# A change to a kernel

A Trainium2 kernel in Tile. Each change is traced through the code before it is run; then its result is given, and at the end why.

## The inputs

From the reference program:

~~~python
D_MODEL = 2048
BATCH = 1
SEQ = 128
DEPTH = 1
DEC_BATCH = 1
DEC_SEQ = 256
PAST_LEN = 128
GRID_W = 64
CHUNK = 128
EPS = 1e-6
M_HEADS = 4
M_DK = 256
M_DV = 256
M_WIDTH = M_HEADS * M_DV
R_HEADS = 8
R_DK = 128
R_DV = 128
R_WIDTH = R_HEADS * R_DV
ROPE_BASE = 10000.0
ROPE_FREQS = R_DK // 4
S_HEADS = 16
S_P = 64
S_GROUPS = 2
S_N = 128
S_WIDTH = S_HEADS * S_P
CONV_W = 4
CONV_CH = S_WIDTH + 2 * S_GROUPS * S_N
D_FF = 4 * D_MODEL
N_BRANCH = 3
IN_SIZES = (M_HEADS * M_DK, M_HEADS * M_DK, M_WIDTH, M_WIDTH, 2 * M_HEADS, 2 * M_HEADS,
            R_HEADS * R_DK, R_HEADS * R_DK, R_WIDTH, R_WIDTH,
            S_WIDTH, CONV_CH, 2 * S_HEADS,
            N_BRANCH * D_MODEL)
IN_COLS = sum(IN_SIZES)
kernel_name = "hybrid_mlstm_retnet_ssd_diffusion_step"
_first_inputs = setup_inputs
_narrow_inputs = setup_inputs
~~~

The reference program's inputs, by name, type and shape:

~~~text
x_prompt: float32 [1, 128, 2048]
x_sample: float32 [1, 256, 2048]
c: float32 [1, 2048]
state_mlstm_C: float32 [1, 1, 2, 4, 256, 256]
state_mlstm_n: float32 [1, 1, 2, 4, 256]
state_mlstm_m: float32 [1, 1, 2, 4]
state_ret: float32 [1, 1, 2, 8, 128, 128]
state_ssd: float32 [1, 1, 2, 16, 64, 128]
c_ctx: float32 [2048]
w_mod: float32 [1, 2048, 12288]
b_mod: float32 [1, 12288]
norm_mix_g: float32 [1, 2048]
norm_mlp_g: float32 [1, 2048]
w_in: float32 [1, 2048, 16944]
m_igate_b: float32 [1, 2, 4]
m_fgate_b: float32 [1, 2, 4]
m_norm_g: float32 [1, 1024]
r_decay: float32 [1, 2, 8]
r_norm_g: float32 [1, 1024]
s_conv_w: float32 [1, 4, 1536]
s_conv_b: float32 [1, 1536]
s_dt_bias: float32 [1, 2, 16]
s_a_log: float32 [1, 2, 16]
s_d: float32 [1, 16]
s_norm_g: float32 [1, 1024]
w_br_m: float32 [1, 1024, 2048]
w_br_r: float32 [1, 1024, 2048]
w_br_s: float32 [1, 1024, 2048]
w_out: float32 [1, 2048, 2048]
w_ff1: float32 [1, 2048, 8192]
w_ff2: float32 [1, 8192, 2048]
final_norm_g: float32 [2048]
~~~

## The kernel

This version passes the check below. Parts that the changes do not touch are left out, as marked.

~~~python
from collections import deque
from contextlib import ExitStack
import concourse.bass as bass
import concourse.tile as tile
from concourse import mybir
from concourse._compat import with_exitstack
F32 = mybir.dt.float32
F32R = mybir.dt.float32r
AF = mybir.ActivationFunctionType
ALU = mybir.AluOpType
PSUM = bass.MemoryType.PSUM
DRAM = bass.MemoryType.DRAM
D = 2048
T = 384
KT = D // 128
DFF = 8192
EPS = 1e-6
MQ, MK, MV, MO, MI = 0, 1024, 2048, 3072, 4096
RQ, RK, RV, RG = 4112, 5136, 6160, 7184
SZ, SX, SDT, GL = 8208, 9232, 10768, 10800
# ... lines 21 to 37 stand in the diff
                norm_mlp_g, w_in, m_igate_b, m_fgate_b, m_norm_g, r_decay, r_norm_g, s_conv_w, s_conv_b,
                s_dt_bias, s_a_log, s_d, s_norm_g, w_br_m, w_br_r, w_br_s, w_out, w_ff1, w_ff2,
# ... lines 40 to 46 stand in the diff
            kw = {"space": space} if space is not None else {"side": side, "reuse_waits": "tile"}
            self.p = self.st.enter_context(tc.tile_pool(name=name, bufs=1, **kw))
        def __call__(self, shape, name, bufs=1, tag=None, dt=F32):
            return self.p.tile(shape, dt, name=name, tag=tag or name, bufs=bufs)
        def close(self):
            self.st.close()
    psum = Pool("psum", space=PSUM)
    dram = Pool("dram", space=DRAM)
    cst = Pool("cst")
    strm = Pool("strm")
    hp = Pool("hp")
    P = {}
    def bank(name="sb"):
# ... lines 60 to 67 stand in the diff
        act.activation(out=out, in_=in_, func=AF.Copy, **kw)
    def tt(eng, out, a, b, op):
        eng.tensor_tensor(out=out, in0=a, in1=b, op=op)
    def bcast(ap, axis, n):
        u = ap.unsqueeze(axis)
        s = list(u.shape)
        s[axis] = n
        return u.to_broadcast(s)
    def mm(out, l, r, start=True, stop=True):
        pe.matmul(out, l, r, start=start, stop=stop)
    def tp(out, in_):
# ... lines 79 to 125 stand in the diff
            b.evac(b.ps)
            b.ps = None
            if b.post:
                b.post()
        pend_evac.clear()
    def later(n, fn):
        delayed.append([n, fn])
    def run_delayed(everything=False):
        cur = delayed[:]
        delayed.clear()
        for e in cur:
            e[0] -= 1
            if e[0] <= 0 or everything:
                e[1]()
            else:
                delayed.append(e)
    def bg_steps(n):
        while n and bg:
# ... lines 144 to 146 left out
            except StopIteration:
                bg.popleft()
    def drain():
# ... lines 150 to 156 stand in the diff
            if k0 == 0 and blk.sync:
                flush_evac()
# ... lines 159 to 165 stand in the diff
                if k0 == 0:
                    blk.ps = [gbank(), gbank()] + ([bank()] if blk.kind == "B5" else [])
                    if blk.kind == "B2":
                        mm(blk.ps[0], zcol, zero, True, False)
                for kk in range(uk):
                    k = k0 + kk
                    ah, al = blk.operand(k)
                    first, last = k == 0, k == blk.kt - 1
# ... lines 174 to 179 left out
                    else:
                        for t_ in range(3):
# ... lines 182 to 184 left out
                            else:
                                o = blk.ps[t_ // 2][:, 256 * (t_ % 2):256 * (t_ % 2) + 256]
                                st = first and t_ == 2
                            mm(o, ah[:, ts_], wh[:, kk], st, False)
# ... lines 189 to 196 stand in the diff
        flush_evac()
    cp = cst([128, CWID], "cp")
    def K(n):
        o, s = CW[n]
        return cp[:, o:o + s]
    ident, ones = K("ident"), K("ones")
    start = Pool("start", "right")
    xt = start([128, 3, D], "xt")
# ... lines 205 to 230 stand in the diff
    lg = cst([128, 16], "lg")
    sdv = cst([128, 16], "sdv")
    pool.memset(biasv, 0.0)
    pool.memset(alog, 0.0)
# ... lines 235 to 249 stand in the diff
    zcol = cs[0:1].bitcast(mybir.dt.bfloat16).rearrange("p k (m e) -> p (k m) e", e=8)[:, :, 4]
    pt = bank()
    tp(pt[:, 0:32], crow)
# ... lines 253 to 258 left out
    gmix, gmlp, b_sh, b_sc = (vec[:, 16 * i:16 * i + 16] for i in range(4))
    dve.tensor_scalar(out=b_sc, in0=b_sc, scalar1=1.0, scalar2=None, op0=ALU.add)
    gm, gr, gs = vec[:, 64:72], vec[:, 72:80], vec[:, 80:88]
# ... lines 262 to 268 stand in the diff
        dve.tensor_copy(out=vec[:, 64:164], in_=p[:, 0:100])
    scr_mod = dram([2, 2, D], "scr_mod")
    macc = cst([128, 2, 512], "macc")
# ... lines 272 to 308 stand in the diff
                dve.tensor_copy(out=shF[:, kk], in_=pv)
            else:
                dve.scalar_tensor_tensor(out=scF[:, kk], in0=pv, scalar=1.0, in1=bcast(gmlp[:, kk], 2, 2),
# ... lines 312 to 322 stand in the diff
    graw = start([128, KT, 48], "graw")
    scr_g = dram([3 * KT, 128, T], "scr_g")
# ... lines 325 to 383 stand in the diff
            t = start([128, T], "ht", bufs=2)
            for v, a, b in GRP:
                if k % 2:
                    act.activation(out=t[:, a:b], in_=p[:, a:b], func=AF.Identity, scale=scA[:, k, v:v + 1],
                                   bias=shA[:, k, v:v + 1])
                else:
                    dve.tensor_scalar(out=t[:, a:b], in0=p[:, a:b], scalar1=scA[:, k, v:v + 1],
# ... lines 391 to 452 stand in the diff
        pool.memset(gl_.bitcast(F32), 0.0)
        gv = graw[:, 8 * hf:8 * hf + 8]
        for lo_, n, w, o in ((0, 4, 4, 0), (16, 2, 16, 16)):
            src = gv[:, :, lo_:lo_ + n * w].rearrange("p k (a b) -> p k a b", a=n)
            dh = gh.rearrange("p k (a b) -> p k a b", b=32)[:, :, 0:n, o:o + w]
# ... lines 458 to 478 stand in the diff
        az = Pm([128, T], "az", bufs=2, tag="W")
        u, zp = (Pm([128, T], n, bufs=2, tag="sg") for n in ("u", "zp"))
        p, s = (Pm([128, T], n, bufs=2, tag="qs") for n in ("p_", "s_"))
        s2 = Pm([128, T], "s2")
        dve.scalar_tensor_tensor(out=az, in0=z, scalar=-1.0, in1=z, op0=ALU.mult, op1=ALU.max)
        dve.tensor_scalar(out=zp, in0=z, scalar1=K("sgn"), scalar2=0.0, op0=ALU.mult, op1=ALU.max)
# ... lines 485 to 501 left out
        act.copy(out=sh, in_=spl[64:128])
        yield
        av = Pm([64, 1], "av")
        mmv, dmv, dmm = K("mm")[0:64], K("dm")[0:64], K("dmm")[0:64]
        dve.scalar_tensor_tensor(out=av, in0=alog, scalar=-1.0, in1=dmv, op0=ALU.mult, op1=ALU.mult)
        y = u[0:64]
        dve.tensor_scalar(out=y, in0=spl[0:64], scalar1=av, scalar2=None, op0=ALU.mult)
# ... lines 509 to 514 stand in the diff
        yT = Pm([128, 192], "yT")
        dve.tensor_copy(out=yT, in_=yp[:, 0:192])
        yield
        cp_ = bank()
        for c_ in range(3):
# ... lines 520 to 522 left out
        act.copy(out=CS, in_=cp_[0:64, 0:T])
        yield
        R1, M = p[0:64], s[0:64]
        dve.tensor_scalar(out=R1, in0=z[0:64], scalar1=mmv, scalar2=None, op0=ALU.mult)
        dve.scalar_tensor_tensor(out=R1, in0=CS, scalar=dmm, in1=R1, op0=ALU.mult, op1=ALU.add)
        for c_ in range(3):
# ... lines 529 to 564 left out
        sp.dma_start(out=scr[0], in_=TT)
        sp.dma_start(out=scr[1], in_=E)
        sp.dma_start(out=scr[2], in_=CS)
        sp.dma_start(out=scr3, in_=e3[:, 0:3])
# ... lines 569 to 579 left out
        for q, src in enumerate((R1, Q2, Q3)):
# ... lines 581 to 589 left out
            else:
                dve.tensor_copy(out=colC, in_=pv)
                for d in range(2):
                    act.activation(out=colC[:, :, 32 * d:32 * d + 16], in_=colC[:, :, 32 * d:32 * d + 16], func=AF.Exp)
        yield
        tt(dve, wdt, colB, colC, ALU.mult)
# ... lines 596 to 602 stand in the diff
            t = Pm([128, 2, T], "qT", bufs=2)
            for i in range(2):
                act.copy(out=t[:, i], in_=ps[i][:, 0:T])
            heads[h] = {"q": t}
        return f
    def m_evac_k(h):
        def f(ps):
            t = Pm([128, 2, T], "kT", bufs=2)
            for i in range(2):
                dve.tensor_scalar(out=t[:, i], in0=ps[i][:, 0:T], scalar1=0.0625, scalar2=None, op0=ALU.mult)
            heads[h]["k"] = t
        return f
    def m_evac_v(h):
        def f(ps):
            t = Pm([128, 3, 258], "v1", bufs=2)
            pool.memset(t[:, :, 256:258], 1.0)
            act.copy(out=t[:, 0:2, 0:256], in_=r3(ps[0], 2))
            dve.tensor_copy(out=t[:, 2, 0:256], in_=ps[1][:, 0:256])
            heads[h]["v"] = t
            bg.append(m_scan(h))
        return f
    def m_scan(h):
# ... lines 625 to 637 left out
        for c_ in range(3):
# ... lines 639 to 642 left out
        act.copy(out=ktok[:, 2], in_=b1[:, 0:256])
        yield
        sT = bank()
        for c_ in range(3):
# ... lines 647 to 691 left out
        sq = Pm([128, 4], "sq", bufs=2)
        for c_ in range(3):
# ... lines 694 to 703 left out
            for d in range(2):
# ... lines 705 to 712 left out
                else:
                    dve.scalar_tensor_tensor(out=hb[:, c_], in0=p_[:, 0:256], scalar=r, in1=hb[:, c_],
                                             op0=ALU.mult, op1=ALU.add)
# ... lines 716 to 722 stand in the diff
        for t in range(2):
            p_ = bank()
# ... lines 725 to 729 left out
    def m_evac_o(h):
        def f(ps):
            for i in range(2):
                sg = Pm([128, T], "sg", bufs=2)
# ... lines 734 to 744 stand in the diff
    def m_end():
        p_ = bank()
        tp(p_[0:16, 0:128], nTt)
# ... lines 748 to 759 left out
    for h in range(4):
        strip(W, MO + 256 * h, KT, h_op, m_evac_o(h), pre=drain if h == 3 else None, post=m_end if h == 3 else None)
# ... lines 762 to 860 left out
        for c_ in range(3):
# ... lines 862 to 867 left out
        p_ = bank()
        cb = bank()
        for c_ in range(3):
# ... lines 871 to 922 left out
        def f(ps):
            Ps, y_s = P["s"], P["y_s"]
            if j == 0:
                SS["sqs"] = Ps([128, T], "sqs", tag="xc")
            sqs = SS["sqs"]
            for i in range(2):
                ct = 2 * j + i
                sz = Ps([128, T], "sz", bufs=2, tag="xp")
                act.activation(out=sz, in_=ps[i][:, 0:T], func=AF.Silu)
                tt(pool, y_s[:, ct], y_s[:, ct], sz, ALU.mult)
                s2 = Ps([128, T], "s2_", bufs=2, tag="ac")
                act.activation(out=sqs if ct == 0 else s2, in_=y_s[:, ct], func=AF.Square)
                if ct:
                    tt(pool, sqs, sqs, s2, ALU.add)
                pool.tensor_scalar(out=y_s[:, ct], in0=y_s[:, ct], scalar1=gs[:, ct:ct + 1], scalar2=None, op0=ALU.mult)
        return f
    def s_end():
        p_ = bank()
        mm(p_[:, 0:T], ones, SS["sqs"])
        run_delayed(True)
# ... lines 943 to 955 stand in the diff
        strip(W, SX + 256 * j, KT, h_op, s_conv(j))
    ahead = set((1, j) for j in range(8))
    def gate_ahead(b, j, pool_, tag):
        def f(ps):
            for i in range(2):
                sg = P[pool_]([128, T], "ga_", bufs=2, tag=tag)
                act.activation(out=sg, in_=ps[i][:, 0:T], func=AF.Sigmoid)
# ... lines 963 to 968 stand in the diff
        strip(W, SZ + 256 * j, KT, h_op, s_evac_z(j), pre=drain if j == 3 else None, post=(lambda: bg.append(s_end())) if j == 3 else None)
    RR = {}
    def r_begin():
# ... lines 972 to 975 left out
        for d in range(2):
            act.activation(out=RR["wk"][:, 8 * d:8 * d + 8], in_=lg[:, 8 * d:8 * d + 8], func=AF.Exp,
                           scale=K("wkp")[:, d:d + 1])
# ... lines 979 to 981 left out
    def r_evac_qk(p, which):
        def f(ps):
            Pr = P["r"]
            t = Pr([128, 3, 256], which + "tok", bufs=2)
            src = r_tok(ps)
            act.activation(out=t[:, 0], in_=src[0], func=AF.Copy, scale=1.0 if which == "q" else 128.0 ** -0.5)
            for c_ in (1, 2):
                cos, sin = (K(n + which)[:, 64 * c_ - 64:64 * c_] for n in ("cos", "sin"))
                t1, t2 = Pr([128, 4, 64], "rt1"), Pr([128, 4, 64], "rt2")
# ... lines 991 to 1000 left out
        def f(ps):
            t = P["r"]([128, 3, 256], "vtok", bufs=2)
            src = r_tok(ps)
            for c_ in range(3):
                act.copy(out=t[:, c_], in_=src[c_])
            heads[p]["v"] = t
            bg.append(r_scan(p))
        return f
    def r_scan(p):
        Pr = P["r"]
        Hd = heads.pop(p)
        qt, kt, v = Hd["q"], Hd["k"], Hd["v"]
# ... lines 1013 to 1018 left out
        for hh in range(2):
# ... lines 1020 to 1073 left out
            act.copy(out=o[:, hh], in_=op[:, 0:T])
            yield
            jk = Pr([128, T], "jk", tag="sg", bufs=2)
# ... lines 1077 to 1083 stand in the diff
        yield
# ... lines 1085 to 1098 left out
        def f(ps):
            for i in range(2):
                sg = P["r"]([128, T], "sg", bufs=2)
                act.activation(out=sg, in_=ps[i][:, 0:T], func=AF.Silu)
                tt(pool, sg, sg, RR[2 * p + i], ALU.mult)
                y_split(2 * p + i, sg)
        return f
    def r_end():
        run_delayed(True)
        P["r"].close()
        P["g"] = Pool("pg", "right")
# ... lines 1110 to 1115 stand in the diff
        strip(W, RV + 256 * p, KT, h_op, r_evac_v(p), "B2")
    for p in range(4):
        strip(W, RG + 256 * p, KT, h_op, r_evac_g(p), pre=drain if p == 3 else None, post=r_end if p == 3 else None)
# ... lines 1119 to 1121 left out
    seq = [(1, j) for j in range(8)] + [(0, j) for j in (4, 5, 6, 7, 0, 1, 2, 3)] + [(2, j) for j in range(8)]
# ... lines 1123 to 1129 left out
        def f(ps):
            sg = GG[n] = P["g"]([128, 2, T], "sg", bufs=3)
            for i in range(2):
                act.activation(out=sg[:, i], in_=ps[i][:, 0:T], func=AF.Sigmoid)
        return f
    def b_evac(n):
        def f(ps):
            b, j = seq[n]
            mg, sg = P["mg"], GG.pop(n)
            for i in range(2):
                k = 2 * j + i
                if b == 2:
                    tt(pool, sg[:, i], sg[:, i], P["Rs"], ALU.mult)
                if b == 1:
                    tt(dve, mg[:, k], ps[i][:, 0:T], sg[:, i], ALU.mult)
                else:
                    tt(dve, sg[:, i], ps[i][:, 0:T], sg[:, i], ALU.mult)
                    tt(pool, mg[:, k], mg[:, k], sg[:, i], ALU.add)
            g_load(n + 2)
# ... lines 1149 to 1169 left out
    def merged_end():
        mg_split(14)
        mg_split(15)
        P["g"].close()
# ... lines 1174 to 1185 stand in the diff
        for i in range(3):
            sp.dma_start(out=x2[:, i], in_=xsrc[i])
        P["o"] = Pool("po", "right")
# ... lines 1189 to 1198 left out
        def f(ps):
            x2, ga = P["x2"], P["ga"]
            q = slice(512 * n, 512 * n + 512)
            if n == 3:
                act.activation(out=P["r2"], in_=P["r2"], func=AF.Sqrt)
            for i in range(3):
                t = P["o"]([128, 512], "to", bufs=3)
                tt(dve, t, ps[i], ga[:, min(i, 1), q], ALU.mult)
                tt(dve if n == 3 else pool, x2[:, i, q], x2[:, i, q], t, ALU.add)
                act.activation(out=t, in_=x2[:, i, q], func=AF.Square, accum_out=P["sso"][:, i, n:n + 1])
            if n < 3:
                bg.append(x2_turn(n))
        return f
    def turn(k):
        p_ = bank()
# ... lines 1214 to 1217 left out
    def x2_turn(n):
        for k in range(4 * n, 4 * n + 4):
            yield
            turn(k)
    def norm2():
# ... lines 1223 to 1229 stand in the diff
            dve.tensor_scalar(out=dg[:, i], in0=ident, scalar1=r[:, i:i + 1], scalar2=None, op0=ALU.mult)
        for k in (12, 13):
            turn(k)
        p_ = bank()
# ... lines 1234 to 1238 left out
        hi = P["h2i"] = P["h2"]([128, KT, T], "h2i", dt=F32R)
        lo = P["h2l"] = P["h2"]([128, KT, T], "h2l", dt=F32R)
# ... lines 1241 to 1248 left out
                turn(14 + k)
# ... lines 1250 to 1257 stand in the diff
        P["rf"] = P["f"]([128, 3], "rf")
# ... lines 1259 to 1264 stand in the diff
        return P["ahi"][:, k], P["alo"][:, k]
    def f1_evac(j):
# ... lines 1267 to 1273 stand in the diff
                tt(dve, P["alo"][:, k], t, P["ahi"][:, k].bitcast(F32), ALU.subtract)
        return f
    def f2_evac(fc, n):
        def f(ps):
            x2 = P["x2"]
            q = slice(512 * n, 512 * n + 512)
# ... lines 1280 to 1286 stand in the diff
                    act.activation(out=t, in_=x2[:, i, q], func=AF.Square, accum_out=P["ssf"][:, i, n:n + 1])
                    if n < 3:
                        tt(pool, x2[:, i, q], x2[:, i, q], P["fg"][:, q], ALU.mult)
        return f
    def h2_end():
        P["h2"].close()
# ... lines 1293 to 1308 stand in the diff
        if i == 1:
            rnd(x2[:, i, 0:1536], x2[:, i, 0:1536], scale=r[:, i:i + 1])
# ... lines 1311 to 1335 left out
    cp = np.zeros((128, CWID), f)
# ... lines 1337 to 1351 left out
    pos = np.arange(256)
# ... lines 1353 to 1368 left out
def kernel(**inputs):
# ... lines 1370 to 1376 left out
    for name in ["cpack"] + _INS:
        a = _constants() if name == "cpack" else _np.ascontiguousarray(inputs[name])
        arrays[f"in_{name}_dram"] = a
        args.append(nc.dram_tensor(f"in_{name}_dram", a.shape, _mybir.dt.from_np(a.dtype), kind="ExternalInput").ap())
    for i, (shape, dtype) in enumerate(_OUTS):
        dt = _mybir.dt.from_np(_np.dtype(dtype))
        args.append(nc.dram_tensor(f"out_{i}_dram", shape, dt, kind="ExternalOutput").ap())
# ... lines 1384 to 1388 left out
~~~

## The check

Each version is built for the chip and then run in the instruction-level simulator with its race detector on. The run must end, and the outputs must be finite and agree with the reference within bounds. A version can fail by a data race, a semaphore race, a deadlock, NaN or inf, wrong values, a read of memory that it has not written, or a refusal by the build. The simulator fills memory that was never written with NaN and refuses most reads of bytes that still belong to an earlier tile. Tile gives a tile its slot at its first write; tiles of one tag take their slots in the order in which the code first writes them, while other ready work may be reordered; a deadlock over slots is found when the kernel is built. The race detector takes semaphore waits and drains, with what follows from them, as order. Queue order serves between TensorE's matmuls and transposes, except in the row-tile case below; on another engine it does not order a compute instruction's write after an earlier compute instruction's read, whatever the distance. It also counts as data races, when nothing orders them, two engines on one PSUM bank and 32-partition quadrant, reads included; two matmuls from different row tiles of one tiling mode into one bank and quadrant; and two Pool instructions in which different Q7 cores both read or both write the same 16 partitions, the cores being counted from each operand's start partition. A wait on an engine's compute instruction covers its earlier compute instructions. Most reads of SBUF or PSUM bytes last written under another tensor's name are refused, padding included.

## Change 1, to the kernel above

~~~diff
--- before.py
+++ after.py
@@ -21,17 +21,16 @@
 GRP = ((0, 0, 128), (1, 128, 384))
 CW = {}
 CWID = 0
-for _n, _s in (("ident", 128), ("triU", 128), ("triL", 128), ("relF", 128), ("relB", 128),
-               ("bigF", 128), ("bigB", 128), ("pqF", 128), ("pqB", 128),
-               ("cosq", 128), ("sinq", 128), ("cosk", 128), ("sink", 128), ("ones", 128),
-               ("wkp", 2), ("sel2", 2), ("mm", 1), ("dm", 1), ("dmm", 1), ("sgn", 1), ("eps", 1)):
+for _n, _s in (("ident", 128), ("wkp", 2), ("sel2", 2), ("mm", 1), ("dm", 1), ("dmm", 1), ("sgn", 1), ("eps", 2),
+               ("triU", 128), ("triL", 128), ("relF", 128), ("relB", 128), ("bigF", 128), ("bigB", 128),
+               ("pqF", 128), ("pqB", 128), ("cosq", 128), ("sinq", 128), ("cosk", 128), ("sink", 128), ("ones", 128)):
     CW[_n] = (CWID, _s)
     CWID += _s
-CWID += CWID % 2
+CW0 = CW["triU"][0]
 class Block:
     def __init__(self, kind, operand, evac, kt, post=None, pre=None, sync=False):
         self.kind, self.operand, self.evac, self.kt = kind, operand, evac, kt
-        self.post, self.pre, self.sync, self.ps = post, pre, sync, None
+        self.post, self.pre, self.sync, self.ps, self.pops = post, pre, sync, None, 0
 @with_exitstack
 def hybrid_step(ctx: ExitStack, tc: tile.TileContext, cpack, x_prompt, x_sample, c, state_mlstm_C,
                 state_mlstm_n, state_mlstm_m, state_ret, state_ssd, c_ctx, w_mod, b_mod, norm_mix_g,
@@ -40,7 +39,7 @@
                 final_norm_g, y_prompt, y_sample, new_C, new_n, new_m, new_ret, new_ssd):
     nc = tc.nc
     act, dve, pool, pe, sp = nc.scalar, nc.vector, nc.gpsimd, nc.tensor, nc.sync
-    RAWB, SPB = 3, 3
+    RAWB, SPB = 6, 3
     class Pool:
         def __init__(self, name, side="left", space=None):
             self.st = ExitStack()
@@ -60,8 +59,8 @@
         return psum([128, 512], name, bufs=3, tag="s")
     def gbank(name="gb"):
         return psum([128, 512], name, bufs=4, tag="g")
-    def raw_tile(name="raw"):
-        return strm([128, 2048], name, bufs=RAWB, tag="raw")
+    def raw_tile():
+        return strm([128, 1024], "raw", bufs=RAWB)
     def r3(ap, a):
         return ap.rearrange("p (a b) -> p a b", a=a)
     def rnd(out, in_, **kw):
@@ -79,47 +78,53 @@
         n = in_.shape[0]
         pe.transpose(out, in_, ident[0:n, 0:n])
     raw_list, unit_list = [], []
-    raws, splits = {}, {}
+    raws, splits, done = {}, {}, set()
     pos = {"raw": 0, "split": 0, "used": 0}
     pend_evac, bg, delayed = [], deque(), []
-    tune = {"bg": 1, "mods": False, "due": 0}
+    tune = {"bg": 1, "rate": 0.0, "due": 0.0, "pops": 3}
     mods = deque()
     def strip(w, c0, kt, operand, evac, kind="A", row0=0, post=None, pre=None, sync=False):
-        nk, ncol, uk = (4, 512, 2) if kind == "B5" else (8, 256, 4)
+        uk, ncol = (2, 512) if kind == "B5" else (4, 256)
         blk = Block(kind, operand, evac, kt, post, pre, sync)
-        for r in range(kt // nk):
-            a = row0 + r * nk * 128
-            src = w[a:a + nk * 128, c0:c0 + ncol].rearrange("(k p) f -> p k f", p=128)
-            raw_list.append((src, nk))
-            for u in range(nk // uk):
-                unit_list.append((blk, len(raw_list) - 1, u, r * nk + u * uk, uk))
-            tune["due"] += nk // uk
-            if mods and tune["mods"] and tune["due"] >= 4:
-                tune["due"] = 0
+        blk.pops = tune["pops"]
+        for k0 in range(0, kt, uk):
+            a = row0 + k0 * 128
+            raw_list.append((w[a:a + uk * 128, c0:c0 + ncol].rearrange("(k p) f -> p k f", p=128), uk))
+            unit_list.append((blk, len(raw_list) - 1, k0, uk))
+            tune["due"] += tune["rate"]
+            if mods and tune["due"] >= 1:
                 m = mods.popleft()
-                raw_list.append((mod_src(*m), 4))
-                unit_list.append((Block("M", m, None, KT), len(raw_list) - 1, 0, 0, 1))
-    def emit_raws(n=None):
-        while pos["raw"] < (len(raw_list) if n is None else n) and (n or pos["raw"] - pos["used"] < RAWB):
+                tune["due"] -= 3 if m[2] == 7 else 1
+                raw_list.append((mod_src(*m), 2))
+                unit_list.append((Block("M", m, None, KT), len(raw_list) - 1, 0, 1))
+    def raw_done(i):
+        done.add(i)
+        while pos["used"] in done:
+            done.discard(pos["used"])
+            pos["used"] += 1
+    def emit_raws():
+        while pos["raw"] < min(len(raw_list), pos["used"] + RAWB):
             src, nk = raw_list[pos["raw"]]
             t = raw_tile()
-            sp.dma_start(out=r3(t, nk) if nk else t, in_=src)
+            sp.dma_start(out=r3(t, nk), in_=src)
             raws[pos["raw"]] = t
             pos["raw"] += 1
     def emit_splits(n):
         while pos["split"] < min(n, len(unit_list)):
             i = pos["split"]
-            blk, ri, u, k0, uk = unit_list[i]
-            emit_raws(ri + 1)
+            blk, ri, k0, uk = unit_list[i]
+            emit_raws()
+            while ri not in raws:
+                pop_mods(1)
+                emit_raws()
             if blk.kind != "M":
-                s = raws[ri][:, 1024 * u:1024 * u + 1024]
+                s = raws.pop(ri)
                 hi = strm([128, 1024], "whi", bufs=SPB, dt=F32R)
                 lo = strm([128, 1024], "wlo", bufs=SPB, dt=F32R)
                 rnd(hi, s)
                 tt(dve, lo, s, hi.bitcast(F32), ALU.subtract)
                 splits[i] = (r3(hi, uk), r3(lo, uk))
-                if u == 1:
-                    pos["used"] += 1
+                raw_done(ri)
             pos["split"] += 1
     def flush_evac():
         for b in pend_evac:
@@ -150,7 +155,7 @@
         while bg:
             bg_steps(1)
     def run_units():
-        for i, (blk, ri, u, k0, uk) in enumerate(unit_list):
+        for i, (blk, ri, k0, uk) in enumerate(unit_list):
             emit_splits(i + SPB)
             emit_raws()
             run_delayed()
@@ -159,7 +164,7 @@
             if k0 == 0 and blk.pre:
                 blk.pre()
             if blk.kind == "M":
-                mod_tile(*blk.operand, raws.pop(ri))
+                mod_tile(*blk.operand, raws.pop(ri), ri)
                 continue
             else:
                 wh, wl = splits.pop(i)
@@ -189,8 +194,7 @@
                             mm(o, ah[:, ts_], wl[:, kk], False, False)
                             mm(o, al[:, ts_], wh[:, kk], False, last and (t_ > 0 or blk.kind == "B5"))
             bg_steps(tune["bg"])
-            for _ in range(min(3, len(dq))):
-                dq.popleft()()
+            pop_mods(blk.pops)
             flush_evac()
             if k0 + uk == blk.kt:
                 pend_evac.append(blk)
@@ -205,26 +209,15 @@
     xsrc = [x_prompt[0], x_sample[0, 0:128], x_sample[0, 128:256]]
     crow = start([32, 128], "crow")
     vr1 = start([64, 128], "vr1")
-    vr2 = start([84, 128], "vr2")
-    vr3 = start([16, 128], "vr3")
     def rows(v):
         return v.rearrange("(a b) -> a b", b=128)
     sp.dma_start(out=crow[0:16], in_=rows(c_ctx))
     sp.dma_start(out=crow[16:32], in_=rows(c[0]))
-    sp.dma_start(out=cp, in_=cpack)
+    sp.dma_start(out=cp[:, 0:CW0], in_=cpack[:, 0:CW0])
     for i in range(3):
         sp.dma_start(out=xt[:, i], in_=xsrc[i])
     for o, v in ((0, norm_mix_g[0]), (16, norm_mlp_g[0]), (32, b_mod[0, 0:D]), (48, b_mod[0, D:2 * D])):
         sp.dma_start(out=vr1[o:o + 16], in_=rows(v))
-    def load_vectors():
-        for o, n, v in ((0, 8, m_norm_g[0]), (8, 8, r_norm_g[0]), (16, 8, s_norm_g[0]), (72, 12, s_conv_b[0])):
-            sp.dma_start(out=vr2[o:o + n], in_=rows(v))
-        for w in range(4):
-            sp.dma_start(out=vr2[24 + 12 * w:36 + 12 * w], in_=rows(s_conv_w[0, w]))
-        for d in range(2):
-            for h in range(4):
-                o = d * 8 + h * 2
-                sp.dma_start(out=vr3[o:o + 2], in_=rows(state_mlstm_n[0, 0, d, h]))
     biasv = cst([128, 1], "biasv")
     alog = cst([64, 1], "alog")
     m0 = cst([64, 1], "m0")
@@ -235,15 +228,9 @@
     pool.memset(m0, 0.0)
     def colv(v):
         return v.rearrange("(a b) -> a b", b=1)
-    def load_small():
-        for d in range(2):
-            sp.dma_start(out=biasv[32 * d:32 * d + 4], in_=colv(m_igate_b[0, d]))
-            sp.dma_start(out=biasv[64 + 32 * d:68 + 32 * d], in_=colv(m_fgate_b[0, d]))
-            sp.dma_start(out=biasv[32 * d + 16:32 * d + 32], in_=colv(s_dt_bias[0, d]))
-            sp.dma_start(out=alog[32 * d + 16:32 * d + 32], in_=colv(s_a_log[0, d]))
-            sp.dma_start(out=m0[32 * d:32 * d + 4], in_=colv(state_mlstm_m[0, 0, d]))
-            sp.dma_start(out=lg[:, 8 * d:8 * d + 8], in_=r_decay[0, d].partition_broadcast(128))
-        sp.dma_start(out=sdv, in_=s_d[0].partition_broadcast(128))
+    later_loads = deque()
+    def load_later(dst, src):
+        later_loads.append(lambda: sp.dma_start(out=dst, in_=src))
     cs = cst([128, KT, 32], "cs")
     pool.memset(cs, 0.0)
     zero = cs[0:1].bitcast(mybir.dt.bfloat16)[:, :, 32:64]
@@ -262,7 +249,7 @@
     convw = vec[:, 88:136].rearrange("p (w t) -> p w t", w=4)
     convb = vec[:, 136:148]
     n0T = vec[:, 148:164]
-    def take_vectors():
+    def take_vectors(vr2, vr3):
         p = bank()
         tp(p[:, 0:84], vr2)
         tp(p[:, 84:100], vr3)
@@ -272,37 +259,32 @@
     dq = deque()
     def mod_src(m, q, r):
         o = m * D + 512 * q
-        return w_mod[0, 512 * r:512 * r + 512, o:o + 512].rearrange("(k p) f -> p k f", p=128)
-    def mod_tile(m, q, r, t):
-        t = r3(t, 4)
-        if r == 0:
-            bm = mod_tile.bm = cst([64, 512], "bm")
-            o = m * D + 512 * q
-            sp.dma_start(out=bm[0:1], in_=b_mod[0:1, o:o + 512])
+        return w_mod[0, 256 * r:256 * r + 256, o:o + 512].rearrange("(k p) f -> p k f", p=128)
+    def mod_init(m, q):
+        o = m * D + 512 * q
+        for v in range(2):
+            sp.dma_start(out=macc[0:1, v], in_=b_mod[0:1, o:o + 512])
+    def mod_begin():
+        if quarters:
+            m, q = quarters.popleft()
+            dq.extendleft((None, lambda: mod_init(m, q), None, lambda: pool.memset(macc, 0.0), None, None))
+    def mod_tile(m, q, r, t, ri):
+        t = r3(t, 2)
         def op(kk, v):
-            k = 4 * r + kk
-            if k == 0:
-                dve.tensor_scalar(out=macc[:, v], in0=t[:, kk], scalar1=cs[:, k, v:v + 1], scalar2=None, op0=ALU.mult)
-            else:
-                dve.scalar_tensor_tensor(out=macc[:, v], in0=t[:, kk], scalar=cs[:, k, v:v + 1], in1=macc[:, v],
-                                         op0=ALU.mult, op1=ALU.add)
-        def done():
-            pos["used"] += 1
-            if r == 3:
-                dq.append(lambda: mod_end(m, q, mod_tile.bm))
-        for kk in range(4):
-            for v in range(2):
-                dq.append(lambda kk=kk, v=v: op(kk, v))
-        dq.append(done)
-    def mod_end(m, q, bm):
+            dve.scalar_tensor_tensor(out=macc[:, v], in0=t[:, kk], scalar=cs[:, 2 * r + kk, v:v + 1], in1=macc[:, v],
+                                     op0=ALU.mult, op1=ALU.add)
+        def last():
+            op(1, 1)
+            raw_done(ri)
+        dq.extend((lambda: op(0, 0), lambda: op(0, 1), lambda: op(1, 0), last))
+        if r == 7:
+            dq.extend((None, lambda: mod_end(m, q)))
+    def mod_end(m, q):
         p = bank()
         if m in (3, 4):
             for j in range(4):
                 for v in range(2):
-                    o = p[:, 2 * j + v:2 * j + v + 1]
-                    f = slice(128 * j, 128 * j + 128)
-                    mm(o, macc[:, v, f], ones[:, 0:1], True, False)
-                    mm(o, bm[0:1, f], ones[0:1, 0:1], False, True)
+                    mm(p[:, 2 * j + v:2 * j + v + 1], macc[:, v, 128 * j:128 * j + 128], ones[:, 0:1])
             kk = slice(4 * q, 4 * q + 4)
             pv = r3(p[:, 0:8], 4)
             if m == 3:
@@ -312,11 +294,20 @@
                                          op0=ALU.add, op1=ALU.mult)
         else:
             for v in range(2):
-                mm(p[32 * v:32 * v + 32], ones[:, 0:32], macc[:, v], True, False)
-                mm(p[32 * v:32 * v + 32], ones[0:1, 0:32], bm[0:1], False, True)
-            act.copy(out=bm, in_=p[0:64])
+                mm(p[32 * v:32 * v + 32], ones[:, 0:32], macc[:, v])
+            row = macc[0:64, 0]
+            act.copy(out=row, in_=p[0:64])
             for v in range(2):
-                sp.dma_start(out=scr_mod[0 if m == 2 else 1, v:v + 1, 512 * q:512 * q + 512], in_=bm[32 * v:32 * v + 1])
+                later(1, lambda v=v: sp.dma_start(out=scr_mod[0 if m == 2 else 1, v:v + 1, 512 * q:512 * q + 512],
+                                                  in_=row[32 * v:32 * v + 1]))
+        mod_begin()
+    def pop_mods(n):
+        while n and dq:
+            f = dq.popleft()
+            if f is None:
+                break
+            f()
+            n -= 1
     ss = start([128, 3], "ss")
     rst = start([128, 3], "rst")
     acc = start([128, KT, T], "acc")
@@ -325,59 +316,72 @@
     junk = acc.rearrange("p k t -> p (k t)")
     for i in range(3):
         act.activation(out=junk[:, D * i:D * i + D], in_=xt[:, i], func=AF.Square, accum_out=ss[:, i:i + 1])
-    act.activation(out=rst, in_=ss, func=AF.Sqrt, scale=1.0 / D, bias=K("eps"))
+    act.activation(out=rst, in_=ss, func=AF.Sqrt, scale=1.0 / D, bias=K("eps")[:, 0:1])
     dve.reciprocal(out=rst, in_=rst)
     scA, shA, scF, shF = (cst([128, KT, 2], n) for n in ("scA", "shA", "scF", "shF"))
     hhi = hp([128, KT, T], "hhi", dt=F32R)
     hlo = hp([128, KT, T], "hlo", dt=F32R)
-    NG = 8
-    mraw, wraw, wsp, mps = {}, {}, {}, {}
-    def st_mod_load(i, m):
-        for hf in range(2):
-            t = start([128, 8, 256], "mraw", bufs=3)
-            o = m * D + 256 * i
-            sp.dma_start(out=t, in_=w_mod[0, 1024 * hf:1024 * hf + 1024, o:o + 256].rearrange("(k p) f -> p k f", p=128))
-            mraw[i, m, hf] = t
-    def st_w_load(i, hf):
-        t = raw_tile()
-        o = GL + D + 1024 * hf
-        sp.dma_start(out=r3(t, 2), in_=w_in[0, 256 * i:256 * i + 256, o:o + 1024].rearrange("(k p) f -> p k f", p=128))
-        wraw[i, hf] = t
-    def st_load(i):
-        if i < NG:
-            st_mod_load(i, 1)
-            st_w_load(i, 0)
-            st_mod_load(i, 0)
-            st_w_load(i, 1)
-    def st_gemv(i, m):
-        if i >= NG:
+    groups = [(k, 1) for k in range(4)] + [(k, 2) for k in range(4, KT, 2)]
+    NG = len(groups)
+    todo, mraw, wraw, wsp, mps = deque(), {}, {}, {}, {}
+    held = {"m": 0, "w": 0}
+    units = [(g, u) for g in range(NG) for u in range(2 * groups[g][1])]
+    for g, (k0, n) in enumerate(groups):
+        seq = [("m", (g, m, hf), w_mod[0, 1024 * hf:1024 * hf + D // n, m * D + 128 * k0:m * D + 128 * k0 + 128 * n], KT // n)
+               for m in (1, 0) for hf in range(n)]
+        ws = [("w", (g, u), w_in[0, 128 * k0:128 * k0 + 128 * n, GL + D + 1024 // n * u:GL + D + 1024 // n * u + 1024 // n], n)
+              for u in range(2 * n)]
+        todo.extend(seq + ws if n == 1 else seq[0:2] + ws[0:2] + seq[2:4] + ws[2:4])
+    def st_pump():
+        while todo and held[todo[0][0]] < (4 if todo[0][0] == "m" else RAWB):
+            kind, key, src, nk = todo.popleft()
+            held[kind] += 1
+            t = start([128, 2048], "mraw", bufs=4) if kind == "m" else raw_tile()
+            sp.dma_start(out=r3(t, nk), in_=src.rearrange("(k p) f -> p k f", p=128))
+            (mraw if kind == "m" else wraw)[key] = r3(t, nk)
+    def st_scale(g):
+        k0, n = groups[g]
+        xi = xt[:, :, 128 * k0:128 * k0 + 128 * n]
+        tt(pool, xi, xi, bcast(rst, 2, 128 * n), ALU.mult)
+    def st_gemv(g, m):
+        if g >= NG:
             return
+        n = groups[g][1]
         if m == 1:
-            mps[i] = bank("gemv")
-            xi = xt[:, :, 256 * i:256 * i + 256]
-            tt(pool, xi, xi, bcast(rst, 2, 256), ALU.mult)
-        o = 0 if m else 256
-        for hf in range(2):
-            t = mraw.pop((i, m, hf))
-            for kk in range(8):
-                k, g = 8 * hf + kk, kk % 4
-                mm(mps[i][32 * g:32 * g + 32, o:o + 256], cs[:, k], t[:, kk], k < 4, k >= 12)
+            mps[g] = bank("gemv")
+        o = 0 if m else 128 * n
+        for hf in range(n):
+            t = mraw.pop((g, m, hf))
+            nk = KT // n
+            for kk in range(nk):
+                k = nk * hf + kk
+                q = k % 4
+                mm(mps[g][32 * q:32 * q + 32, o:o + 128 * n], cs[:, k], t[:, kk], k < 4, k >= 12)
+            held["m"] -= 1
         if m == 0:
-            r = macc[:, i % 2]
-            act.copy(out=r, in_=mps.pop(i))
-            mps[i] = r
-    def st_build(i):
-        if i >= NG:
+            p = mps.pop(g)
+            mps[g] = macc[:, g % 2, 0:256 * n]
+            act.copy(out=mps[g], in_=p[:, 0:256 * n])
+            if g + 1 < NG:
+                st_scale(g + 1)
+        st_pump()
+    def st_vec(g):
+        if g >= NG:
             return
-        r = mps.pop(i)
+        k0, n = groups[g]
+        r = mps.pop(g)
         p = bank()
-        for j in range(4):
+        for j in range(2 * n):
             mm(p[:, 2 * j:2 * j + 2], r[:, 128 * j:128 * j + 128], K("sel2"))
-        kk = slice(2 * i, 2 * i + 2)
-        tt(dve, scA[:, kk], r3(p[:, 0:4], 2), bcast(b_sc[:, kk], 2, 2), ALU.add)
+        kk = slice(k0, k0 + n)
+        tt(dve, scA[:, kk], r3(p[:, 0:2 * n], n), bcast(b_sc[:, kk], 2, 2), ALU.add)
         tt(dve, scA[:, kk], scA[:, kk], bcast(gmix[:, kk], 2, 2), ALU.mult)
-        tt(dve, shA[:, kk], r3(p[:, 4:8], 2), bcast(b_sh[:, kk], 2, 2), ALU.add)
-        for k in (2 * i, 2 * i + 1):
+        tt(dve, shA[:, kk], r3(p[:, 2 * n:4 * n], n), bcast(b_sh[:, kk], 2, 2), ALU.add)
+    def st_build(g):
+        if g >= NG:
+            return
+        k0, n = groups[g]
+        for k in range(k0, k0 + n):
             p = bank()
             for c_ in range(3):
                 tp(p[:, 128 * c_:128 * c_ + 128], xt[:, c_, 128 * k:128 * k + 128])
@@ -391,62 +395,48 @@
                                       scalar2=shA[:, k, v:v + 1], op0=ALU.mult, op1=ALU.add)
             rnd(hhi[:, k], t)
             tt(dve, hlo[:, k], t, hhi[:, k].bitcast(F32), ALU.subtract)
-    def st_split(n):
-        i, u = divmod(n, 4)
-        if i >= NG:
+    def st_split(i):
+        if i >= len(units):
             return
-        s_ = r3(wraw[i, u // 2], 2)[:, :, 512 * (u % 2):512 * (u % 2) + 512]
-        hi = strm([128, 2, 512], "whi", bufs=SPB, dt=F32R)
-        lo = strm([128, 2, 512], "wlo", bufs=SPB, dt=F32R)
+        g, u = units[i]
+        n = groups[g][1]
+        w = 1024 // n
+        s_ = wraw.pop((g, u))
+        hi = strm([128, n, w], "whi", bufs=SPB, dt=F32R)
+        lo = strm([128, n, w], "wlo", bufs=SPB, dt=F32R)
         rnd(hi, s_)
         tt(dve, lo, s_, hi.bitcast(F32), ALU.subtract)
-        wsp[n] = (hi, lo)
-    def st_unit(n):
-        i, u = divmod(n, 4)
-        st_split(n + 2)
-        wh, wl = wsp.pop(n)
-        for c_ in range(4):
+        wsp[i] = (hi, lo)
+        held["w"] -= 1
+        st_pump()
+    def st_half(i, half):
+        g, u = units[i]
+        k0, n = groups[g]
+        if half:
+            st_split(i + 2)
+        wh, wl = wsp[i]
+        nc_ = 8 // n
+        for c_ in range(nc_ // 2 * half, nc_ // 2 * half + nc_ // 2):
             p = gbank()[:, 0:T]
             q = slice(128 * c_, 128 * c_ + 128)
-            for kk in range(2):
-                k = 2 * i + kk
+            for kk in range(n):
+                k = k0 + kk
                 mm(p, wh[:, kk, q], hhi[:, k], kk == 0, False)
                 mm(p, wh[:, kk, q], hlo[:, k], False, False)
-                mm(p, wl[:, kk, q], hhi[:, k], False, kk == 1)
-            a = acc[:, 4 * u + c_]
-            if i == 0:
+                mm(p, wl[:, kk, q], hhi[:, k], False, kk == n - 1)
+            a = acc[:, nc_ * u + c_]
+            if g == 0:
                 act.copy(out=a, in_=p)
+            elif n == 1 and c_ % 2:
+                t = start([128, T], "at", bufs=2)
+                act.copy(out=t, in_=p)
+                tt(pool, a, a, t, ALU.add)
             else:
                 tt(dve, a, a, p, ALU.add)
-                if i == NG - 1:
+                if g == NG - 1:
                     act.activation(out=a, in_=a, func=AF.Sigmoid)
-    st_load(0)
-    load_vectors()
-    st_load(1)
-    st_split(0)
-    st_split(1)
-    st_gemv(0, 1)
-    st_gemv(0, 0)
-    st_build(0)
-    for i in range(NG):
-        if i:
-            st_load(i + 1)
-        if i == 2:
-            load_small()
-            sp.dma_start(out=graw[:, :, 0:16], in_=w_in[0, :, MI:MI + 16].rearrange("(k p) f -> p k f", p=128))
-            sp.dma_start(out=graw[:, :, 16:48], in_=w_in[0, :, SDT:SDT + 32].rearrange("(k p) f -> p k f", p=128))
-            take_vectors()
-        st_unit(4 * i)
-        st_gemv(i + 1, 1)
-        st_unit(4 * i + 1)
-        st_gemv(i + 1, 0)
-        st_unit(4 * i + 2)
-        st_build(i + 1)
-        st_unit(4 * i + 3)
-    def h_op(k):
-        return hhi[:, k], hlo[:, k]
-    gps = gbank()
-    for hf in range(2):
+    gates_w = []
+    def g_prep(hf):
         gh = strm([128, 8, 128], "gh", bufs=SPB, dt=F32R, tag="whi")
         gl_ = strm([128, 8, 128], "gl_", bufs=SPB, dt=F32R, tag="wlo")
         pool.memset(gh.bitcast(F32), 0.0)
@@ -458,21 +448,73 @@
             dl = gl_.rearrange("p k (a b) -> p k a b", b=32)[:, :, 0:n, o:o + w]
             rnd(dh, src)
             tt(dve, dl, src, dh.bitcast(F32), ALU.subtract)
-        for kk in range(8):
-            k = 8 * hf + kk
-            mm(gps[:, 0:T], gh[:, kk], hhi[:, k], k == 0, False)
-            mm(gps[:, 0:T], gh[:, kk], hlo[:, k], False, False)
-            mm(gps[:, 0:T], gl_[:, kk], hhi[:, k], False, k == KT - 1)
+        gates_w.append((gh, gl_))
+    st_pump()
+    st_scale(0)
+    st_gemv(0, 1)
+    st_gemv(0, 0)
+    st_vec(0)
+    st_build(0)
+    st_split(0)
+    st_split(1)
+    def st_m1(g):
+        st_gemv(g, 1)
+    def st_m0(g):
+        st_gemv(g, 0)
+    nxt = {1: {0: (st_m1,), 1: (st_m0,), 2: (st_vec, st_build)}, 2: {1: (st_m1,), 3: (st_m0,), 4: (st_vec,), 5: (st_build,)}}
+    i = 0
+    for g, (k0, n) in enumerate(groups):
+        if g == 4:
+            vr2, vr3 = start([84, 128], "vr2", tag="vr1"), start([16, 128], "vr3", tag="crow")
+            load_later(graw[:, :, 16:48], w_in[0, :, SDT:SDT + 32].rearrange("(k p) f -> p k f", p=128))
+            load_later(graw[:, :, 0:16], w_in[0, :, MI:MI + 16].rearrange("(k p) f -> p k f", p=128))
+            load_later(cp[:, CW0:], cpack[:, CW0:])
+            for o, n_, v in ((0, 8, m_norm_g[0]), (8, 8, r_norm_g[0]), (16, 8, s_norm_g[0]), (72, 12, s_conv_b[0])):
+                load_later(vr2[o:o + n_], rows(v))
+            load_later(vr2[24:72], s_conv_w[0].rearrange("w (a b) -> (w a) b", b=128))
+            load_later(vr3, state_mlstm_n[0, 0].rearrange("d h (t p) -> (d h t) p", p=128))
+            for d in range(2):
+                load_later(biasv[32 * d:32 * d + 4], colv(m_igate_b[0, d]))
+                load_later(biasv[64 + 32 * d:68 + 32 * d], colv(m_fgate_b[0, d]))
+                load_later(biasv[32 * d + 16:32 * d + 32], colv(s_dt_bias[0, d]))
+                load_later(alog[32 * d + 16:32 * d + 32], colv(s_a_log[0, d]))
+                load_later(m0[32 * d:32 * d + 4], colv(state_mlstm_m[0, 0, d]))
+            load_later(lg, r_decay[0].rearrange("d h -> (d h)").partition_broadcast(128))
+            load_later(sdv, s_d[0].partition_broadcast(128))
+        if g == NG - 1:
+            take_vectors(vr2, vr3)
+        for h_ in range(4 * n):
+            if g == NG - 1 and h_ in (4, 6):
+                g_prep(h_ // 2 - 2)
+            st_half(i + h_ // 2, h_ % 2)
+            if later_loads:
+                later_loads.popleft()()
+            for f in nxt[n].get(h_, ()):
+                f(g + 1)
+        i += 2 * n
+    def h_op(k):
+        return hhi[:, k], hlo[:, k]
+    gps = gbank()
+    for k in range(KT):
+        gh, gl_ = gates_w[k // 8]
+        mm(gps[:, 0:T], gh[:, k % 8], hhi[:, k], k == 0, False)
+        mm(gps[:, 0:T], gh[:, k % 8], hlo[:, k], False, False)
+        mm(gps[:, 0:T], gl_[:, k % 8], hhi[:, k], False, k == KT - 1)
+    for r_ in range(2):
+        t = raws[r_] = raw_tile()
+        sp.dma_start(out=r3(t, 4), in_=w_in[0, 512 * r_:512 * r_ + 512, MQ:MQ + 256].rearrange("(k p) f -> p k f", p=128))
+    pos["raw"] = 2
     for j in range(4):
         sp.dma_start(out=scr_g[KT + 4 * j:KT + 4 * j + 4].rearrange("k p t -> p k t"), in_=acc[:, 4 * j:4 * j + 4])
     start.close()
+    gt = Pool("gt", "right")
     ypm = Pool("ypm", "right")
     Pm = P["m"] = Pool("pm", "right")
-    colA, colB, colC, colE = (cst([128, 3, 64], n) for n in ("colA", "colB", "colC", "colE"))
-    wdt = cst([128, 3, 64], "wdt")
+    colA, colB, colC, colE = (gt([128, 3, 64], n) for n in ("colA", "colB", "colC", "colE"))
+    wdt = gt([128, 3, 64], "wdt")
     scr = dram([3, 64, T], "scr")
     scr3 = dram([64, 3], "scr3")
-    asc = cst([128, 64, 3], "asc")
+    asc = gt([128, 64, 3], "asc")
     def gates():
         z = Pm([128, T], "z", bufs=2, tag="W")
         act.activation(out=z, in_=gps[:, 0:T], func=AF.Identity, bias=biasv)
@@ -509,6 +551,7 @@
         nm = Pm([64, 1], "nm")
         dve.tensor_scalar(out=nm, in0=mmv, scalar1=-1.0, scalar2=None, op0=ALU.mult)
         dve.scalar_tensor_tensor(out=y, in0=sh, scalar=nm, in1=y, op0=ALU.mult, op1=ALU.add)
+        yield
         yp = bank()
         for c_ in range(3):
             tp(yp[:, 64 * c_:64 * c_ + 64], y[:, 128 * c_:128 * c_ + 128])
@@ -596,7 +639,7 @@
         sp.dma_start(out=asc, in_=scr3.partition_broadcast(128))
         yield
     y_m = ypm([128, 8, T], "y_m")
-    nTt = cst([128, 16], "nTt")
+    nTt = gt([128, 16], "nTt")
     heads = {}
     def m_evac_q(h):
         def f(ps):
@@ -716,7 +759,7 @@
             jk = Pm([128, 256], "jk", bufs=1)
             act.activation(out=jk, in_=hb[:, c_], func=AF.Square, accum_out=sq[:, c_:c_ + 1])
             yield
-        act.activation(out=sq[:, 0:3], in_=sq[:, 0:3], func=AF.Sqrt, scale=1.0 / 256, bias=K("eps"))
+        act.activation(out=sq[:, 0:3], in_=sq[:, 0:3], func=AF.Sqrt, scale=1.0 / 256, bias=K("eps")[:, 0:1])
         dve.reciprocal(out=sq[:, 0:3], in_=sq[:, 0:3])
         tt(pool, hb, hb, bcast(sq[:, 0:3], 2, 256), ALU.mult)
         yield
@@ -734,11 +777,13 @@
                 act.activation(out=sg, in_=ps[i][:, 0:T], func=AF.Sigmoid)
                 tt(pool, y_m[:, 2 * h + i], y_m[:, 2 * h + i], sg, ALU.mult)
         return f
-    mods.extend((m, q, r) for m in (4, 3, 2, 5) for q in range(4) for r in range(4))
+    quarters = deque((m, q) for m in (2, 4, 3, 5) for q in range(4))
+    mods.extend((m, q, r) for m, q in quarters for r in range(8))
+    mod_begin()
+    tune.update(rate=0.6, pops=3)
     W = w_in[0]
     bg.append(gates())
     for h in range(4):
-        tune["mods"] = True
         strip(W, MQ + 256 * h, KT, h_op, m_evac_q(h))
         strip(W, MK + 256 * h, KT, h_op, m_evac_k(h))
         strip(W, MV + 256 * h, KT, h_op, m_evac_v(h), "B2")
@@ -943,13 +988,14 @@
         P["s"].close()
         P["hl"] = Pool("hl", "right")
         Rs = P["Rs"] = P["hl"]([128, T], "Rs")
-        act.activation(out=Rs, in_=p_[:, 0:T], func=AF.Sqrt, scale=1.0 / 1024, bias=K("eps"))
+        act.activation(out=Rs, in_=p_[:, 0:T], func=AF.Sqrt, scale=1.0 / 1024, bias=K("eps")[:, 0:1])
         dve.reciprocal(out=Rs, in_=Rs)
         P["yhi"] = P["hl"]([128, 8, T], "yhi", dt=F32R)
         P["ylo"] = [None] * 8
         P["r"] = Pool("pr", "right")
         r_begin()
         yield
+    tune["rate"] = 0.0
     strip(W, SX + 1024, KT, h_op, s_conv(4))
     strip(W, SX + 1280, KT, h_op, s_conv(5))
     for j in range(4):
@@ -963,6 +1009,7 @@
                 later(1, lambda i=i, sg=sg: sp.dma_start(out=scr_g[b * KT + 2 * j + i], in_=sg))
         ahead.add((b, j))
         strip(W, GL + b * D + 256 * j, KT, h_op, f)
+    tune.update(rate=0.25, pops=2)
     for j in range(4):
         gate_ahead(0, j, "s", "ac")
     for j in range(4):
@@ -1077,7 +1124,7 @@
             tt(dve, jk, o[:, hh], o[:, hh], ALU.mult)
             rh = rs[:, 3 * hh:3 * hh + 3]
             dve.tensor_reduce(out=rh, in_=r3(jk, 3), axis=mybir.AxisListType.X, op=ALU.add)
-            act.activation(out=rh, in_=rh, func=AF.Sqrt, scale=1.0 / 128, bias=K("eps"))
+            act.activation(out=rh, in_=rh, func=AF.Sqrt, scale=1.0 / 128, bias=K("eps")[:, 0:1])
             dve.reciprocal(out=rh, in_=rh)
             tt(pool, r3(o[:, hh], 3), r3(o[:, hh], 3), bcast(rh, 2, 128), ALU.mult)
         yield
@@ -1110,6 +1157,7 @@
         P["mg"] = P["g"]([128, KT, T], "mg")
         g_load(0)
         g_load(1)
+    tune.update(rate=0.25, pops=2)
     for p in range(4):
         strip(W, RQ + 256 * p, KT, h_op, r_evac_qk(p, "q"), "B2")
         strip(W, RK + 256 * p, KT, h_op, r_evac_qk(p, "k"), "B2")
@@ -1174,12 +1222,16 @@
         P["hl"].close()
         P["ys"].close()
         ypm.close()
+        gt.close()
         x2_begin()
+    tune.update(rate=0.6, pops=3)
     after = {7: lambda: load_branch(y_m), 15: lambda: load_branch(P["y_s"]), 23: merged_end}
     for n, (b, j) in enumerate(seq):
         if (b, j) not in ahead:
             strip(W, GL + b * D + 256 * j, KT, h_op, g_evac(n), post=mh_begin if n == 23 else None)
         strip((w_br_m, w_br_r, w_br_s)[b][0], 256 * j, 8, y_op, b_evac(n), post=after.get(n))
+    print("mods left", len(mods))
+    tune.update(rate=0.4, pops=3)
     def x2_begin():
         P["x"] = Pool("px", "right")
         x2 = P["x2"] = P["x"]([128, 3, D], "x2")
@@ -1223,7 +1275,7 @@
         drain()
         o, x2, r = P["o"], P["x2"], P["r2"]
         dve.tensor_reduce(out=r, in_=P["sso"], axis=mybir.AxisListType.X, op=ALU.add)
-        act.activation(out=r, in_=r, func=AF.Sqrt, scale=1.0 / D, bias=K("eps"))
+        act.activation(out=r, in_=r, func=AF.Sqrt, scale=1.0 / D, bias=K("eps")[:, 0:1])
         dve.reciprocal(out=r, in_=r)
         dg = o([128, 3, 128], "dg2")
         for i in range(3):
@@ -1250,8 +1302,6 @@
         o.close()
         P["f"] = Pool("pf", "right")
         P["gf"] = P["f"]([128, 2, D], "gf")
-        for v in range(2):
-            sp.dma_start(out=P["gf"][:, v], in_=scr_mod[1, v].partition_broadcast(128))
         P["ahi"] = P["f"]([128, KT, T], "ahi", dt=F32R)
         P["alo"] = P["f"]([128, KT, T], "alo", dt=F32R)
         P["ssf"] = P["f"]([128, 3, 4], "ssf")
@@ -1259,6 +1309,8 @@
         dve.memset(P["rf"], 1.0)
     for n in range(4):
         strip(w_out[0], 512 * n, KT, m_op, o_evac(n), "B5", post=norm2 if n == 3 else None)
+    print("mods left", len(mods))
+    tune.update(rate=1.0, pops=5)
     def h2_op(k):
         return P["h2i"][:, k], P["h2l"][:, k]
     def a_op(k):
@@ -1267,7 +1319,7 @@
         def f(ps):
             for i in range(2):
                 k = 2 * j + i
-                t = macc[:, i, 0:T]
+                t = P["f"]([128, T], "tr", bufs=2, tag="t2")
                 act.activation(out=t, in_=ps[i][:, 0:T], func=AF.Relu)
                 tt(pool, t, t, t, ALU.mult)
                 rnd(P["ahi"][:, k], t)
@@ -1280,7 +1332,7 @@
             if fc == 3 and n == 3:
                 act.activation(out=P["rf"], in_=P["rf"], func=AF.Sqrt)
             for i in range(3):
-                t = macc[:, i % 2]
+                t = P["f"]([128, 512], "t2", bufs=2)
                 tt(dve, t, ps[i], P["gf"][:, min(i, 1), q], ALU.mult)
                 tt(dve if fc == 3 and n == 3 else pool, x2[:, i, q], x2[:, i, q], t, ALU.add)
                 if fc == 3:
@@ -1293,16 +1345,24 @@
         P["e"] = Pool("pe", "left")
         P["fg"] = P["e"]([128, D], "fg")
         sp.dma_start(out=P["fg"], in_=final_norm_g.partition_broadcast(128))
+    def gf_load():
+        print("mods left", len(mods), len(dq))
+        while dq:
+            pop_mods(1)
+        run_delayed(True)
+        for v in range(2):
+            sp.dma_start(out=P["gf"][:, v], in_=scr_mod[1, v].partition_broadcast(128))
     for fc in range(4):
         for j in range(8):
             strip(w_ff1[0], 2048 * fc + 256 * j, KT, h2_op, f1_evac(j), sync=fc == 0 and j == 0,
-                  post=h2_end if fc == 3 and j == 7 else None)
+                  pre=gf_load if fc == 0 and j == 7 else None, post=h2_end if fc == 3 and j == 7 else None)
         for n in range(4):
             strip(w_ff2[0], 512 * n, KT, a_op, f2_evac(fc, n), "B5", row0=2048 * fc)
+    print("mods left", len(mods))
     run_units()
     x2, r = P["x2"], P["rf"]
     dve.tensor_reduce(out=r, in_=P["ssf"], axis=mybir.AxisListType.X, op=ALU.add)
-    act.activation(out=r, in_=r, func=AF.Sqrt, scale=1.0 / D, bias=K("eps"))
+    act.activation(out=r, in_=r, func=AF.Sqrt, scale=1.0 / D, bias=K("eps")[:, 0:1])
     dve.reciprocal(out=r, in_=r)
     dst = [y_prompt[0], y_sample[0, 0:128], y_sample[0, 128:256]]
     for i in (1, 0, 2):
~~~

### Trace

1. Hunks in diff order.
- Constants are reordered, `eps` widened to 2, and `CW0` marks the split.
- `RAWB` goes 3 to 6 with raw tiles of 1024 columns.
- `strip`, `emit_raws`, `emit_splits` and `run_units` now use one raw per unit, `done` tracks completion, and `pops` is set per block.
- `cp` is loaded in two parts; small loads go through `later_loads`; `vr2`/`vr3` take tags `vr1`/`crow`.
- `mod_init` seeds `macc` with the bias by DMA; `bm` is gone.
- The start phase is regrouped (`groups`, `st_pump`, `st_half`, `g_prep`), and two raws are preloaded.
- Pool `gt` takes `colA`..`nTt` from `cst`.
- `eps` uses become `[:, 0:1]`, rates change, FF scratch moves from `macc` to tag `t2`, and `gf` is loaded in `gf_load`.

2. Constants. `CW0` = 128+2+2+1+1+1+1+2 = 138; the total is 138 + 13·128 = 1802, as before (1801 rounded up). Does anything read past column 138 before the second load? The start phase uses `ident`, `sel2` and `eps[:, 0:1]`, all in the first part. `ones` is first read by `mod_end`. The host lines that fill `cp` are left out.

3. `later_loads` holds 3+4+2+10+2 = 21 entries, one popped per `st_half` from g = 4. Groups 4 to 8 give 40 halves, so all are issued before `take_vectors` at g = 9. Rows: `vr2[24:72]` gets row 24+12w+a, which matches `convw` at 88 = 64+24; `vr3` row is 8d+2h+t, as in the removed loop. `vr1` and `crow` have had their last printed reads by then, so the shared slots free. The bytes 84×128 and 16×128 are fully written: 24+48+12 and 16 rows.

4. Start groups: four of n=1, six of n=2, so NG = 10. Can `mraw.pop` or `wraw.pop` miss its key because `st_pump` stops at the head of `todo`?
- First pump: groups 0 and 1, m=4, w=4. `st_gemv(0,1)` and `(0,0)` admit group 2's two m tiles, then its w tiles: w=6. Splits 0 and 1 leave w=4.
- g=0: gemv(1,·) admits group 3's m tiles and w tiles; split 2 and split 3 find group 1's tiles.
- g=3: `st_m1(4)` needs `(4,1,0)` and `(4,1,1)`, admitted during g=1; `st_m0(4)` needs tiles admitted during g=2. Present. It then admits group 5's.
- g=4: split 10 gives w=5, `st_m1(5)` frees two m slots, admits group 6's two and one w; split 11 admits the next. The pattern then repeats.
No key is missing, and held counts never exceed 4 or 6, so the slots also agree.

5. Shapes: n=1 m tile 16×128, w tile 1×1024; n=2 8×256 and 2×512. `acc[:, nc_*u + c_]` covers 8·2 and 4·4 = 16 chunks. `st_scale` runs once per group (0, then g+1 after each m=0). In `st_gemv` each quadrant q starts at k<4 and ends at k≥12; the m=0 start clears bits, but by then the m=1 group is complete, which the Trainium skill's PSUM page allows because only bits are cleared. The `at` branch adds on Pool from SBUF, not PSUM.

6. `g_prep` at h=4 and 6 of g=9 takes `whi`/`wlo` slots. At h=4, the live splits are i+2 and i+3; the third slot was i+1's, whose reads are issued. At h=6, i+2 is finished. Three slots suffice.

7. Start-phase space: `mraw` 32768, `at` 3072, `xt` and `acc` 49152, `graw` and `ht` 6144, rows 1024, `hp` 49152, `strm` 49152, `cst` about 14700. That is about 205,200 of about 212,800 bytes. It fits with over 7 KiB. In the FF phase the added `t2` of 4096 is less than what left `cst`.

8. Raw window. Preloaded raws 0 and 1 are `MQ` rows 0 to 1023. With rate 0.6, `due` is 0.6, then 1.2, so the first M entry is index 2: indices 0 and 1 agree. Could `while ri not in raws` spin for ever? Raw index equals unit index. Unit i+2 needs `used` > i−4. An undone older raw is an M unit below i, whose four ops are already in `dq`; `pop_mods(1)` removes an entry each time, a `None` included, so `raw_done` is reached.

9. Quarter change. `extendleft` reverses, so the front becomes None, None, memset, None, init, None: the memset precedes the bias DMA, and sums add the bias once through partition 0. Can the memset be issued before the delayed `scr_mod` DMA reads `row`? `mod_end` calls `later(1, ...)`; the first None ends that pop call, and the next iteration calls `run_delayed`. Only a stall in `emit_splits` lies between. A stall needs a new-quarter M unit at least four raws old. At rate 1.0, due drops by 3 after r=7, so the sequence is T7,a,b,c,M1,d,M2,e,M3. With backlog of only a few ops and five pops per unit, `mod_end` runs at b or c, and memset at d or so; the first stall falls at M3. At 0.6 the gap is four to five main units with a similar result. The order holds.

10. `gf_load` empties `dq` before `run_delayed(True)`. If another quarter followed, its memset would come before the DMA. Is (5,3) the last there? Visible units: 64·0.6=38.4, then 32·0.25=8, 64·0.25=16, 96·0.6=57.6, 32·0.4=12.8: total 132.8. The last tile is added at 15·10+8 = 158, thus about the 26th of the 28 FF1 units before j=7. So `quarters` is empty when the last `mod_end` calls `mod_begin`, and nothing overwrites `row`. The margin is about two units, and strips in omitted lines could only add to it at nonzero rate. m=2 ends near 40 and m=3 near 120, before `x2_begin` and `norm2` use them.

11. `mod_end` operands: `p[32v:32v+32]` has distinct quadrants; the ScalarE copy `macc[0:64, 0]` follows both matmul reads, which Tile tracks. Rows 0 and 32 are sent out.

12. `gt` opens on the right under `ypm` and closes straight after it: stack order is kept. `macc` is no longer FF scratch, so mods running beside FF1 do not meet it. `gf` is first read in `f2_evac`, after `gf_load`.

13. Weighing: no printed line leads to a fault. The riskiest access is the `gf` read of `scr_mod[1]`, closed by the drain of `dq` and `run_delayed(True)` in `gf_load`, with the count of step 10. Remaining risk lies in omitted uses of `K("eps")` and that narrow margin. The forecast is a pass.

Verdict before the run: it passes the check (chance of passing: 77 in 100).

### Result

The version passed the check.

## Why change 1 passed

A near version produced NaN or inf:

~~~text
NonfiniteError: scr_mod_107 has 65536 nan elements, 25%
~~~

From that version to this one:

~~~diff
--- before.py
+++ after.py
@@ -1232,5 +1232,5 @@
         strip((w_br_m, w_br_r, w_br_s)[b][0], 256 * j, 8, y_op, b_evac(n), post=after.get(n))
     print("mods left", len(mods))
-    tune.update(rate=0.25, pops=2)
+    tune.update(rate=0.4, pops=3)
     def x2_begin():
         P["x"] = Pool("px", "right")
@@ -1311,5 +1311,5 @@
         strip(w_out[0], 512 * n, KT, m_op, o_evac(n), "B5", post=norm2 if n == 3 else None)
     print("mods left", len(mods))
-    tune.update(rate=0.75, pops=4)
+    tune.update(rate=1.0, pops=5)
     def h2_op(k):
         return P["h2i"][:, k], P["h2l"][:, k]
@@ -1347,4 +1347,5 @@
         sp.dma_start(out=P["fg"], in_=final_norm_g.partition_broadcast(128))
     def gf_load():
+        print("mods left", len(mods), len(dq))
         while dq:
             pop_mods(1)
~~~

The place that could most easily have broken is `gf_load`: it reads `scr_mod[1]`, and `while dq:` drains only ops already queued, so every m=5 tile must have been placed in `unit_list` before the FF1 strip j=7. The code's own rule decides this. `due` gains `rate` per unit, a tile costs 1 and the `m[2] == 7` tile 3, so the last of 16 quarters is placed at 15·10+8 = 158.

Printed strips give 38.4+8+16+57.6 = 120 before `w_out`. Here 32·0.4 makes 132.8, and at `rate=1.0` unit 26 of the 28 FF1 units before j=7 reaches 158.

In the near version 32·0.25 gives 128 and 28·0.75 gives 149. Quarter (5,2) is complete at 148, while (5,3) would need 40 units. So its 512 columns of `scr_mod[1]` were not yet written when `gf_load` read them, and the simulator holds NaN there. The message fits exactly: 65536 = 128 partitions × 512 columns, 25% of the 128×2048 broadcast. The two `tune.update` lines prevent this; the added print is inert.

On a chip. No chip run of this version is shown, and a pass in the simulator leaves that open.

The trace in hindsight. The forecast was right. Step 10 decided it: it counted 132.8, 158 and "about the 26th of the 28" units, and all three recount correctly. The near version's one missing quarter supports the same arithmetic: its total lay from 148 to below 158, so left-out lines add less than 9, though not provably nothing. Step 10 also asked whether `mod_begin` could run its memset inside the drain; here `quarters` is empty, so the pass settles that. Step 9's pacing of stalls rested on an assumed small backlog, and the pass settles it only for this schedule.

To carry over. When work is interleaved by a rate and a consumer drains only what is already queued, sum the rates up to the consumer and compare the total with the work's full cost, the last piece included.
